# A change to a kernel

A Trainium2 kernel in raw Bass. Each change is traced through the code before it is run; then its result is given, and at the end why.

## The inputs

From the reference program:

~~~python
D_MODEL = 2048
BATCH = 1
SEQ = 256
DEPTH = 2
GRID_W = 64
HEAD_DIM = 128
A_HEADS = 8
A_KV_HEADS = 2
B_HEADS = 4
B_Q_LORA = 512
B_KV_LORA = 256
B_NOPE = 128
B_ROPE = 64
B_V = 128
C_HEADS = 4
WIN_ROWS = 8
WIN_COLS = 16
D_MIX = A_HEADS * HEAD_DIM + B_HEADS * B_V + C_HEADS * HEAD_DIM
Q_BLOCK = 128
ROPE_THETA = 10000.0
NORM_EPS = 1e-6
IN_SPLITS = (
    A_HEADS * HEAD_DIM,
    A_KV_HEADS * HEAD_DIM,
    A_KV_HEADS * HEAD_DIM,
    A_HEADS * HEAD_DIM,
    B_Q_LORA,
    B_KV_LORA,
    B_ROPE,
    B_HEADS * B_V,
    C_HEADS * HEAD_DIM,
    C_HEADS * HEAD_DIM,
    C_HEADS * HEAD_DIM,
    C_HEADS * HEAD_DIM,
)
D_IN = sum(IN_SPLITS)
DEPTH_2 = 1
MIX_WIDTH = D_MODEL
NSA_HEAD_DIM = 64
NSA_HEADS = (MIX_WIDTH // 2) // NSA_HEAD_DIM
NSA_KV_HEADS = max(1, NSA_HEADS // 4)
NSA_GROUP = NSA_HEADS // NSA_KV_HEADS
NSA_WIDTH = NSA_HEADS * NSA_HEAD_DIM
NSA_KV_WIDTH = NSA_KV_HEADS * NSA_HEAD_DIM
CMP_LEN = 32
CMP_STRIDE = 16
CMP_HIDDEN = 128
EPS = 1e-6
def setup_inputs(seed=0):
    out = dict(first_inputs(seed))
    for name, value in second_inputs(seed + 1).items():
        if name != "x":
            out[name + "_2"] = value
    return out
def setup_inputs(seed=0):
    import zlib
    import numpy as np
    out = dict(_drawn_inputs(seed))
    spreads = {}
    factors = {'b_q_norm': 2.673,
     'b_ada_2': 7.85,
     'g_norm_mix_2': 8.0,
     'g_norm_ffn_2': 26.553,
     'g_norm_final_2': 8.058,
     'cmp_pe_k_2': 8.0,
     'cmp_pe_v_2': 43.693,
     'cmp_k_w1_2': 3.299,
     'cmp_k_w2_2': 3.147,
     'g_nsa_out_2': 64.0,
     'g_ret_out_2': 8.0,
     'peer_u_2': 2.669}
    for name, (base, spread) in spreads.items():
        noise = np.random.default_rng([zlib.crc32(name.encode()), seed]).standard_normal(out[name].shape)
        drawn = base * np.exp(spread * noise) if base else spread * noise
        out[name] = __import__('jax').numpy.asarray(drawn.astype(out[name].dtype))
    for name, factor in factors.items():
        out[name] = (out[name] * factor).astype(out[name].dtype)
    return out
~~~

## The kernel

This version passes the check below. Parts that the changes do not touch are left out, as marked.

~~~python
from contextlib import ExitStack
import numpy as np
import concourse.bass as bass
from concourse import mybir
P = 128
F32 = mybir.dt.float32
F32R = mybir.dt.float32r
BF16 = mybir.dt.bfloat16
U32 = mybir.dt.uint32
ALU = mybir.AluOpType
ACT = mybir.ActivationFunctionType
AX = mybir.AxisListType.X
SEQ, DM = 256, 2048
T = SEQ // P
KD = DM // P
LAYERS = 2
HD = 128
# ... lines 18 to 20 left out
NSA_HEADS, NSA_D = 16, 64
CMP_LEN, CMP_STRIDE = 32, 16
NCMP = (SEQ - CMP_LEN) // CMP_STRIDE + 1
# ... lines 24 to 26 left out
MODS = 6
R = 4
UNIT = 2048
TM_G, FM_G, LAT_G, WO_G = 6, 6, 1, 4
LAYER_G = TM_G + FM_G + LAT_G + WO_G
TM2_G, FM2_G, CMP_G, WQ_G = 3, 10, 1, 4
G_TM2 = LAYERS * LAYER_G
G_FM2 = G_TM2 + TM2_G
G_CMP = G_FM2 + FM2_G
G_WO2 = G_CMP + CMP_G
G_WQ = G_WO2 + WO_G
G_EXP = G_WQ + WQ_G
PARTS = 4
PART = KEYS // PARTS
PART_G = PART // R
EXPERT_ORDER = ("U0", "U1", "V0", "U2", "V1", "U3", "V2", "V3")
G_OF = {name: G_EXP + i * PART_G for i, name in enumerate(EXPERT_ORDER)}
HALVED = "V2"
PASS_G = PART_G // 2
GROUPS = G_EXP + len(EXPERT_ORDER) * PART_G
BATCH = 8
# ... lines 48 to 50 left out
ADA_TM, ADA_FM, ADA_WO = 20, 20, 16
# ... lines 52 to 55 left out
A_WO2 = A_FM2 + ADA_FM2
assert A_WO2 + ADA_WO2 == ADA_UNITS
MOD_CUTS = (0, A_TM2 // 2, A_WO2 // 2, ADA_UNITS // 2)
A_Q, A_K, A_V, B_CQ, C_V, B_CKV, B_KR, TM_W = 0, 1024, 1280, 1536, 2048, 2560, 2816, 3072
# ... lines 60 to 100 left out
class Steps:
    def __init__(self, eng, sem):
        self.eng, self.sem, self.base, self.n = eng, sem, 0, 0
    def region(self, base):
        self.base, self.n = base, 0
    def __call__(self, ins):
        ins.then_inc(self.sem, 1)
# ... lines 108 to 114 stand in the diff
ACTS = WL + 2 * UNIT
GATE_PARTS = 3
TOKEN_COLS = 128
def block(nc, stream, ada, cond, small, const1, const2, decays, keys, nbr_bias, g_post, g_final, x, out):
# ... lines 119 to 121 left out
    def sem(name):
        return ctx.enter_context(nc.semaphore(name))
    with ctx:
        X = sb("X", [P, T, DM])
# ... lines 126 to 128 left out
        mod = sb("mod", [P, MODS * KD])
        mod_parts = sb("mod_parts", [P, ADA_UNITS])
        gsc = sb("gsc", [P, 2, KD])
        stat = sb("stat", [P, 384])
# ... lines 133 to 148 left out
        hh, hl = hhl[:, :, 0, :], hhl[:, :, 1, :]
        wh, wl = sb("wh", [P, 2, UNIT], F32R), sb("wl", [P, 2, UNIT], F32R)
        act_e = [sb("act0", [P, PART, SEQ]), sb("act1", [P, PART, SEQ])]
        ps = ctx.enter_context(nc.psum_tensor("ps", [P, 8, 512], F32))
        def area(at, *dims, buf=BIG):
            n = int(np.prod(dims))
            v = buf[:, at:at + n]
            if len(dims) == 1:
                return v
            names = "abcd"[:len(dims)]
            spec = "p (" + " ".join(names) + ") -> p " + " ".join(names)
            return v.rearrange(spec, **dict(zip(names, dims)))
# ... lines 161 to 166 left out
        Xn = area(ACTS, T, DM)
        hT = area(ACTS + 6144, KD, SEQ)
        Y = area(ACTS, T, DM)
        crow = area(256, 2, ADA_UNIT)
        PT = area(ACTS, T, TM_W)
        PF = area(ACTS + 6144, FM_C, SEQ)
        OT = PF[:, 0:KD, :]
# ... lines 174 to 186 left out
        gpost = area(ACTS + 6144 + KD * SEQ, DM)
        lsquares = area(ROT, T, 512)
# ... lines 189 to 199 left out
        OT2 = [PF2[:, NQ:NQ + 8, :], PF2[:, RG:RG + 8, :]]
# ... lines 201 to 238 left out
        ss2, rstd2 = stat[:, 0:2], stat[:, 2:4]
# ... lines 240 to 242 left out
        ms2 = stat[:, 140:142]
        gw = area(144, T, NGATE, buf=stat)
        cmx, crs = stat[:, 240:272], stat[:, 272:304]
# ... lines 246 to 251 stand in the diff
        a_ready = [sem(f"a_ready{s}") for s in range(2)]
        a_used = sem("a_used")
        loaded, cond_ready = sem("loaded"), sem("cond_ready")
# ... lines 255 to 261 stand in the diff
        ht_full, ht_done = sem("ht_full"), sem("ht_done")
        mod_sum, mod_done = sem("mod_sum"), sem("mod_done")
        dve_step, pool_step = sem("dve_step"), sem("pool_step")
        qss_done, qrs_done = sem("qss_done"), sem("qrs_done")
        qk_ready, tr_full, tr_done, lt_done = sem("qk_ready"), sem("tr_full"), sem("tr_done"), sem("lt_done")
        lat_done, qpe_ready, kpe_full, kpe_done = sem("lat_done"), sem("qpe_ready"), sem("kpe_full"), sem("kpe_done")
# ... lines 268 to 271 left out
        yrs_done = sem("yrs_done")
        pe_passed, pool_passed, dve_passed = sem("pe_passed"), sem("pool_passed"), sem("dve_passed")
# ... lines 274 to 284 left out
        g1_full = sem("g1_full")
# ... lines 286 to 289 left out
        hh_done, hl_done = sem("hh_done"), sem("hl_done")
        nh_done, nl_done = sem("nh_done"), sem("nl_done")
# ... lines 292 to 297 left out
        TM_N = TM_G + WO_G
        N_TM2 = LAYERS * TM_N
        N_WO2 = N_TM2 + TM2_G
        N_FM = LAYERS * FM_G * R
        N_WQ = N_FM + FM2_G * R
        N_U = N_WQ + WQ_G * R
# ... lines 304 to 306 left out
        def _(sp):
# ... lines 308 to 319 left out
            for t in range(T):
                sp.wait_ge(fin_ready, t + 1)
                sp.dma_start(out[0, t * P:(t + 1) * P, :], X[:, t, :]).then_inc(out_done, 16)
            sp.wait_ge(out_done, 16 * T)
        @blk.tensor
        def _(pe):
# ... lines 326 to 328 left out
            def settle():
                pe.sem_inc(pe_passed, 1)
            def keep_awake(n, bank):
                for _ in range(n):
# ... lines 333 to 341 stand in the diff
                        for kk in range(4):
                            w, k = slice(kk * 512, kk * 512 + cols), 4 * s + kk
                            first, end = k == 0, k == KD - 1
                            o = ps[:, 2 * pair + t, 0:cols]
                            mm(o, hh[:, k, tok], wh[:, s % 2, w], start=first, stop=False)
# ... lines 347 to 356 stand in the diff
                    last = mm(ps[:, 4 + c, 0:SEQ], wl[:, c % 2, w], hh[:, k, :], start=False, stop=(k == KD - 1),
                              skip_group_check=True)
                last.then_inc(unit_done, 1)
            def up_narrow(g, c, n):
# ... lines 361 to 363 left out
                for k in range(KD):
                    w = slice(k * P, (k + 1) * P)
                    mm(o, wh[:, c % 2, w], hh[:, k, :], start=(k == 0), stop=False)
                    mm(o, wh[:, c % 2, w], hl[:, k, :], start=False, stop=False)
# ... lines 368 to 392 stand in the diff
                    for c in range(R):
                        up(l * LAYER_G + i + TM_G, c, l * FM_C + i * R + c)
# ... lines 395 to 411 left out
                def scores(j):
                    i, pair = j // 2, 2 * (j % 2)
# ... lines 414 to 476 left out
                for j in range(ROUNDS):
                    i, pair, buf = j // 2, 2 * (j % 2), j % 2
# ... lines 479 to 498 left out
                                      start=(kt == 0), stop=(kt == 1))
# ... lines 500 to 514 stand in the diff
                    last = mm(ps[:, 4, t * NGATE:(t + 1) * NGATE], hT[:, k, t * P:(t + 1) * P],
                              c2("w_gate", KD, NGATE)[:, k, :], start=(k == 0), stop=(k == KD - 1))
# ... lines 517 to 521 left out
            pe.wait_ge(fm_free, N_WQ + R)
# ... lines 523 to 617 left out
            for kind in range(2):
# ... lines 619 to 622 left out
                for c in range(8):
                    for t in range(T):
                        src = (onsa[:, t * NSA_HEADS + 2 * c:t * NSA_HEADS + 2 * c + 2, :].rearrange("p a b -> p (a b)")
# ... lines 626 to 631 left out
            def gate_row(j, bank):
                for k in range(KD):
                    last = mm(ps[:, bank + k // 4, (k % 4) * P:(k % 4 + 1) * P],
                              mod[:, j * KD + k:j * KD + k + 1].to_broadcast([P, P]), ident, start=True, stop=True)
                return last
# ... lines 637 to 647 stand in the diff
                for j in range(BATCH):
                    at = (j % 4) * TOKEN_COLS
# ... lines 650 to 652 left out
            def up_quarter(q):
                g0, n0 = G_OF[f"U{q}"], N_U + q * PART
# ... lines 655 to 699 left out
            def down_halves(q):
                pe.wait_ge(g_used, (q + 1) * PART)
                pe.wait_ge(fm_free, N_U + PARTS * PART + R)
                for p in range(2):
                    g0, n0 = G_OF[HALVED] + p * PASS_G, (q + 1) * PART + p * PASS_G * R
# ... lines 705 to 707 left out
                    def slots(i, first, end):
                        for c in range(R):
                            batch(i * R + (n0 + c), c % 2, 4 * (c % 2) + 2 * (1 - p))
                            down_half_unit(i + g0, c, p, first and c == 0, end and c == R - 1)
                    slots(0, True, False)
# ... lines 713 to 722 stand in the diff
                for j in range(16):
# ... lines 724 to 744 left out
        def _(act):
# ... lines 746 to 767 stand in the diff
                    act.wait_ge(unit_done, g * R + (c - 1))
                return f(blocks(wh[:, c % 2, :], cols), blocks(ring[:, c, :], cols), ACT.Copy)
            def next_high(g, c, free=False, cols=512):
                high(g + (c + 1) // R, (c + 1) % R, free, cols).then_inc(hi_done, 1)
            def rows_slots(dst, g, col, pair, free=False, cols=512, after=512):
                for c in range(R):
                    next_high(g, c, free and c == 0, cols if c < R - 1 else after)
                rows_out(dst, g, col, pair, cols)
            def rows_out(dst, g, col, pair, cols=512):
                act.wait_ge(unit_done, g * R + R)
                f(dst[:, :, bass.ds(col, cols)], ps[:, 2 * pair:2 * pair + 2, 0:cols], ACT.Copy).then_inc(tm_free, 1)
# ... lines 779 to 786 left out
            def half_out(dst, g, c, chunk):
                act.wait_ge(unit_done, g * R + (c + 1))
                f(dst[:, chunk, :], ps[:, 4 + c, SEQ:2 * SEQ], ACT.Copy).then_inc(half_done, 1)
            def shape(dst, n, chunk, func):
                act.wait_ge(fm_free, n + (R + 1))
                act.sem_inc(act_passed, 1)
# ... lines 793 to 797 left out
            with act.Fori(0, LAYERS) as l:
# ... lines 799 to 812 stand in the diff
                for j in range(FM_C - 1):
# ... lines 814 to 820 left out
                for b in range(0, 5, 2):
                    act.wait_ge(tr_full, 8 * l + (b + 1))
                    f(qkT[:, 2 * b:2 * b + 2, :], ps[:, b, :], ACT.Copy).then_inc(tr_done, 1)
                def exps(j):
                    i, buf = j // 2, j % 2
                    act.wait_ge(nb_done, ROUNDS * l + (j + 1))
                    scale = {0: HD ** -0.5, 1: HD ** -0.5, 2: (HD + 64) ** -0.5, 3: 1.0}[i]
                    for h in range(2):
                        for t in range(T):
                            o = prob[buf][:, h, t, :]
                            src = o if i == 3 else ps[:, 2 * buf + h, t * SEQ:(t + 1) * SEQ]
                            last = f(o, src, ACT.Exp, scale=scale, bias=nb[:, buf, 2 * h + t:2 * h + t + 1],
                                     accum_out=rs[:, buf, 2 * h + t:2 * h + t + 1])
# ... lines 834 to 839 left out
                act.wait_ge(unit_done, gl * R + 3)
                f(knT, ps[:, 4:6, :], ACT.Copy).then_inc(lat_done, 1)
                act.wait_ge(unit_done, gl * R + 4)
                f(vB, ps[:, 6:8, :], ACT.Copy).then_inc(lat_done, 1)
                act.sem_inc(hi_done, R)
                for j in range(ROUNDS):
                    act.wait_ge(t_full, ROUNDS * l + (j + 1))
                    f(probT[j % 2], ps[:, 4:6, :], ACT.Copy).then_inc(pt_done, 1)
                    if j < ROUNDS - 2:
                        exps(j + 2)
# ... lines 850 to 870 stand in the diff
            f(gw, ps[:, 4, 0:T * NGATE], ACT.Sigmoid).then_inc(gw_done, 1)
# ... lines 872 to 896 left out
            def nexps(i):
                act.wait_ge(n_nb, i + 1)
                for t in range(T):
                    for r in range(4):
                        p = nprob[i % 2][:, r, 0:P] if t == 0 else nprob[i % 2][:, r, P:3 * P]
                        j = 4 * t + r
                        last = f(p, p, ACT.Exp, scale=NSA_D ** -0.5, bias=nb[:, i % 2, j:j + 1],
                                 accum_out=rs[:, i % 2, j:j + 1])
# ... lines 905 to 912 left out
            for i in range(2):
                act.wait_ge(n_pv, 8 + i + 1)
                src = ps[:, 4:6, :].rearrange("p b (r t e) -> p t (b r) e", r=2, t=T)
# ... lines 916 to 918 left out
            for c in range(8):
                act.wait_ge(ot_full, c // 2 + 1)
                f(OT2[0][:, c, :], ps[:, c // 2, (c % 2) * SEQ:(c % 2 + 1) * SEQ], ACT.Copy,
                  scale=c2("g_nsa")[:, c:c + 1]).then_inc(ot_done, 1)
# ... lines 923 to 935 stand in the diff
                f(stage_h[:, c % 2, :], act_e[q % 2][:, chunk, :], ACT.Copy).then_inc(hi_done, 1)
            def high_pair(g, c, chunk):
                high(g, c)
                f(pairs[c % 2][:, 0, :, :], act_e[0][:, bass.ds(chunk, 2), :], ACT.Copy).then_inc(hi_done, 1)
            def down_halves(q):
                for p in range(2):
                    g0 = G_OF[HALVED] + p * PASS_G
# ... lines 943 to 1039 left out
            for t in range(T):
                f(squares[:, t, :], X[:, t, :], ACT.Square, accum_out=ss2[:, t:t + 1]).then_inc(fss_done, 1)
        @blk.gpsimd
        def _(pool):
            steps = Steps(pool, pool_step)
            pl = nc.gpsimd
            def rsqrt(parts, mean, out_ap, signal):
                pool.sem_inc(pool_passed, 1)
                for o, src, n in parts:
                    steps(pl.tensor_scalar(o, src, 1.0 / n, EPS, ALU.mult, ALU.add))
# ... lines 1050 to 1056 stand in the diff
                    for h in range(2):
                        pool.wait_ge(a_used, (first + i) * 2 + (h + 1))
                        pool.sem_inc(pool_passed, 1)
                        pool.dma_start(aring[:, h, :], ada[first + i, h]).then_inc(a_ready[h], 16)
            pool.dma_start(area(C1, CONST1_W), const1).then_inc(c1_ready, 16)
            pool.wait_ge(loaded, 32)
            with pool.Fori(0, LAYERS) as l:
# ... lines 1064 to 1070 left out
                pool.wait_ge(unit_done, l * (LAYER_G * R) + (TM_G + FM_G) * R)
                pool.sem_inc(pool_passed, 1)
# ... lines 1073 to 1076 left out
                pl.tensor_tensor(nb8, nb8, c1("nbr")[:, None, :].to_broadcast([P, 8, SEQ]), ALU.add).then_inc(bias_masked, 1)
                pool.wait_ge(o_done, ROUNDS * (l + 1))
                pool.sem_inc(pool_passed, 1)
                pool.dma_start(gpost, g_post[l]).then_inc(gpost_ready, 16)
# ... lines 1081 to 1091 stand in the diff
            pool.dma_start(area(C2, CONST2_W), const2).then_inc(c2_ready, 16)
            pl.memset(kcz, 0.0).then_inc(zeroed, 1)
            rstd_of(LAYERS, sq_done, prs_done)
            modulation(A_TM2 // 2, ADA_TM2 + ADA_FM2)
            pool.wait_ge(unit_done, G_CMP * R)
            for w in range(2):
                pl.memset(cmp_in[w], 0.0).then_inc(zeroed, 1)
            pl.memset(kz, 0.0).then_inc(zeroed, 1)
# ... lines 1100 to 1102 left out
            pool.wait_ge(nss_done, 1)
            rsqrt([(hs, hs, NSA_D)], hs, cw, nrs_done)
# ... lines 1105 to 1111 stand in the diff
            rsqrt([(ms2, ss2, DM)], ms2, rstd2, frs_done)
        @blk.vector
        def _(dve):
            v = nc.vector
            st = Steps(dve, dve_step)
# ... lines 1117 to 1140 stand in the diff
                return tt(blocks(wl[:, c % 2, :], cols), blocks(ring[:, c, :], cols), blocks(wh[:, c % 2, :].bitcast(F32), cols),
                          ALU.subtract)
            def next_low(g, c, cols=512):
                low(g + (c + 1) // R, (c + 1) % R, cols).then_inc(lo_done, 1)
            def column_sum(dst, n, c, chunk):
                dve.wait_ge(half_done, n + 1)
                tt(dst[:, chunk, :], dst[:, chunk, :], ps[:, 4 + c, 0:SEQ], ALU.add).then_inc(fm_free, 1)
            def modulation(first, j):
                h = j % 2
                dve.wait_ge(a_ready[h], first * 16 + 16 * (j // 2 + 1))
                w = aring[:, h, :]
                stt(w, w, 1.0, crow[:, h, :], ALU.mult, ALU.mult,
                    accum_out=mod_parts[:, bass.ds(first * 2 + j, 1)]).then_inc(a_used, 1)
            def take_modulation(part):
                first, end = MOD_CUTS[part], MOD_CUTS[part + 1]
                cols = slice(first, end)
                pair = mod_parts[:, 2 * first:2 * end].rearrange("p (a b) -> p a b", b=2)
# ... lines 1158 to 1175 left out
            dve.wait_ge(loaded, 32)
            dve.sem_inc(tm_free, 2)
# ... lines 1178 to 1183 stand in the diff
                st.region(l * DVE_STEPS)
                st(v.tensor_copy(gcol, g_pre[:, l, :]))
# ... lines 1186 to 1189 left out
                for b in range(8):
                    dve.wait_ge(nh_done, l * 8 + (b + 1))
                    for k in (2 * b, 2 * b + 1):
# ... lines 1193 to 1205 stand in the diff
                        modulation(l_ada + (TM_G // 2 - 1) * R, j)
                def squares_of(t):
# ... lines 1208 to 1310 left out
                for j in range(ROUNDS):
                    if j < ROUNDS - 1:
                        normalise(j + 1)
                    else:
                        low(gl + LAT_G, 0).then_inc(lo_done, 1)
                    if j < ROUNDS - 2:
                        maxima(j + 2)
                    dve.wait_ge(pv_full, ROUNDS * l + (j + 1))
                    heads = slice(2 * j, 2 * j + 2)
# ... lines 1320 to 1336 stand in the diff
            take_modulation(0)
            dve.wait_ge(mod_done, 1)
            def scales(a, j):
# ... lines 1340 to 1348 stand in the diff
                    for h in (2 * c, 2 * c + 1):
# ... lines 1350 to 1365 left out
            for w, chunk in ((0, KC), (1, VC)):
                dve.wait_ge(zeroed, w + 2)
                for half in range(2):
                    rows = slice(half * 64, half * 64 + 64)
                    for gp in range(2):
                        for a in range(2):
                            src = PF2[rows, chunk + gp, :].rearrange("p (n b) -> p b n", b=16)[:, :, a:a + NCMP]
# ... lines 1373 to 1477 left out
            v.tensor_reduce(hs[:, 0:16], sq16, AX, ALU.add).then_inc(nss_done, 1)
            dve.wait_ge(nrs_done, 2)
            tt(yret, yret, cw[:, 0:16].unsqueeze(2).to_broadcast([P, 16, HD]), ALU.mult).then_inc(n_normed, 1)
            dve.wait_ge(shaped, LAYERS * GATE_CHUNKS + 8)
            for c in range(8):
                dve.wait_ge(ot_full, 4 + c // 2 + 1)
                stt(OT2[1][:, c, :], ps[:, 4 + c // 2, (c % 2) * SEQ:(c % 2 + 1) * SEQ], c2("g_ret")[:, c:c + 1],
# ... lines 1485 to 1514 stand in the diff
                    column_sum(qP, N_WQ + j - 1, (j - 1) % R, j - 1)
# ... lines 1516 to 1608 left out
            def halves(row):
                return row.rearrange("p t (a two) -> p t a two", two=2)
# ... lines 1611 to 1833 left out
    half = n // 2
# ... lines 1835 to 1909 left out
~~~

## The check

Each version is built for the chip and then run in the instruction-level simulator with its race detector on. The run must end, and the outputs must be finite and agree with the reference within bounds. A version can fail by a data race, a semaphore race, a deadlock, NaN or inf, wrong values, a read of memory that it has not written, or a refusal by the build. The simulator fills memory that was never written with NaN and refuses most reads of bytes that still belong to an earlier tile. The race detector takes semaphore waits and drains, with what follows from them, as order. Queue order serves between TensorE's matmuls and transposes, except in the row-tile case below; on another engine it does not order a compute instruction's write after an earlier compute instruction's read, whatever the distance. It also counts as data races, when nothing orders them, two engines on one PSUM bank and 32-partition quadrant, reads included; two matmuls from different row tiles of one tiling mode into one bank and quadrant; and two Pool instructions in which different Q7 cores both read or both write the same 16 partitions, the cores being counted from each operand's start partition. A wait on an engine's compute instruction covers its earlier compute instructions. Most reads of SBUF or PSUM bytes last written under another tensor's name are refused, padding included.

## Change 1, to the kernel above

~~~diff
--- before.py
+++ after.py
@@ -108,7 +108,7 @@
         self.n += 1
     def done(self):
         self.eng.wait_ge(self.sem, self.base + self.n)
-DVE_STEPS, POOL_STEPS = 60, 7
+DVE_STEPS, POOL_STEPS = 58, 8
 HH = 4672
 WH = HH + 2 * KD * SEQ
 WL = WH + 2 * UNIT
@@ -246,6 +246,8 @@
         cw = stat[:, 304:336]
         hs = stat[:, 336:368]
         ypart, yhalf = area(368, T, WO_G, buf=stat), area(376, T, 2, buf=stat)
+        xs = stat[:, 380:382]
+        grow = area(ACTS + 6144 + KD * SEQ, DM)
         gcol, glat = gsc[:, 0, :], gsc[:, 1, 0:6]
         w_ready = [sem(f"w_ready{s}") for s in range(R)]
         unit_done = sem("unit_done")
@@ -255,7 +257,8 @@
         c1_ready, bias_ready, gpost_ready = sem("c1_ready"), sem("bias_ready"), sem("gpost_ready")
         bias_masked = sem("bias_masked")
         c_ready = sem("c_ready")
-        x_done = sem("x_done")
+        x_done, x_half, xg_done, grow_done = sem("x_done"), sem("x_half"), sem("xg_done"), sem("grow_done")
+        ysq_done, ylast_sq, yg_done = sem("ysq_done"), sem("ylast_sq"), sem("yg_done")
         tm_free, fm_free = sem("tm_free"), sem("fm_free")
         half_done, shaped, act_passed = sem("half_done"), sem("shaped"), sem("act_passed")
         sq_done, prs_done, xn_done = sem("sq_done"), sem("prs_done"), sem("xn_done")
@@ -333,9 +336,19 @@
                     mm(ps[:, bank, 0:P], ident, ident, start=True, stop=True)
             def split(g, c):
                 pe.wait_ge(lo_done, g * R + (c + 1))
-            def rows_group(g, n, pair, cols=512):
+            def operand_part(use, part):
+                pe.wait_ge(hl_done, use * 4 + (part + 1))
+                settle()
+            def norm_part(l, part):
+                pe.wait_ge(nl_done, l * 8 + 2 * (part + 1))
+                settle()
+            def rows_group(g, n, pair, cols=512, use=None, layer=None):
                 pe.wait_ge(tm_free, n + 1)
                 for s in range(R):
+                    if use is not None:
+                        operand_part(use, s)
+                    if layer is not None:
+                        norm_part(layer, s)
                     split(g, s)
                     for t in range(T):
                         tok = slice(t * P, (t + 1) * P)
@@ -347,10 +360,12 @@
                             mm(o, hh[:, k, tok], wl[:, s % 2, w], start=False, stop=False)
                             last = mm(o, hl[:, k, tok], wh[:, s % 2, w], start=False, stop=end)
                     last.then_inc(unit_done, 1)
-            def up(g, c, n):
+            def up(g, c, n, use=None):
                 pe.wait_ge(fm_free, n + 1)
                 split(g, c)
                 for k in range(KD):
+                    if use is not None and k % 4 == 0:
+                        operand_part(use, k // 4)
                     w = slice(k * P, (k + 1) * P)
                     mm(ps[:, 4 + c, :], wh[:, c % 2, w], hhl[:, k, :, :].rearrange("p a b -> p (a b)"), start=(k == 0), stop=False,
                        skip_group_check=True)
@@ -368,25 +383,20 @@
                     last = mm(o, wl[:, c % 2, w], hh[:, k, :], start=False, stop=(k == KD - 1))
                 last.then_inc(unit_done, 1)
             def prenorm(i):
-                pe.wait_ge(xn_done, T * (i + 1))
                 for b in range(8):
+                    if b % 2 == 0:
+                        pe.wait_ge(xn_done, i * 8 + (b + 2))
                     for kk in range(2):
                         k = 2 * b + kk
                         for t in range(T):
                             last = pe.transpose(ps[:, b, kk * SEQ + t * P:kk * SEQ + (t + 1) * P],
                                                 Xn[:, t, k * P:(k + 1) * P], ident)
                     last.then_inc(ht_full, 1)
-            def operand(use):
-                pe.wait_ge(hl_done, use * 2 + 2)
-                settle()
             pe.wait_ge(loaded, 32)
             with pe.Fori(0, LAYERS) as l:
                 prenorm(l)
-                pe.wait_ge(nl_done, l * 8 + 8)
-                settle()
-                with pe.Fori(0, TM_G // 2 - 1) as i:
-                    for p in range(2):
-                        rows_group(l * LAYER_G + i * 2 + p, l * TM_N + i * 2 + p, p)
+                for i in range(TM_G - 2):
+                    rows_group(l * LAYER_G + i, l * TM_N + i, i % 2, layer=None if i else l)
                 for p, cols in ((0, 512), (1, TM_END)):
                     rows_group(l * LAYER_G + (TM_G - 2 + p), l * TM_N + (TM_G - 2 + p), p, cols)
                 with pe.Fori(0, FM_G) as i:
@@ -500,15 +510,12 @@
                     last.then_inc(pv_full, 1)
                 keep_awake(14, 4)
                 pe.wait_ge(o_done, ROUNDS * (l + 1))
-                operand(l)
-                with pe.Fori(0, WO_G // 2) as i:
-                    for p in range(2):
-                        rows_group(l * LAYER_G + i * 2 + (TM_G + FM_G + LAT_G + p), l * TM_N + i * 2 + (TM_G + p), p)
-                keep_awake(64, 7)
+                for i in range(WO_G):
+                    rows_group(l * LAYER_G + (TM_G + FM_G + LAT_G + i), l * TM_N + (TM_G + i), i % 2, use=None if i else l)
+                keep_awake(40, 7)
             prenorm(LAYERS)
-            operand(LAYERS)
             for i in range(TM2_G):
-                rows_group(G_TM2 + i, N_TM2 + i, i % 2)
+                rows_group(G_TM2 + i, N_TM2 + i, i % 2, use=None if i else LAYERS)
             pe.wait_ge(c2_ready, 16)
             for t in range(T):
                 for k in range(KD):
@@ -637,11 +644,10 @@
             pe.wait_ge(mod_done, 2)
             gate_row(2, 4).then_inc(g1_full, 1)
             keep_awake(9, 0)
-            operand(LAYERS + 1)
             for i in range(WO_G):
-                rows_group(G_WO2 + i, N_WO2 + i, i % 2)
+                rows_group(G_WO2 + i, N_WO2 + i, i % 2, use=None if i else LAYERS + 1)
             pe.wait_ge(tm_free, N_WO2 + WO_G + 1)
-            keep_awake(54, 0)
+            keep_awake(24, 0)
             prenorm(LAYERS + 1)
             def batch(n, b, bank):
                 pe.wait_ge(hot_done, n + 1)
@@ -713,10 +719,8 @@
                     with pe.Fori(1, PASS_G - 1) as i:
                         slots(i, False, False)
                     slots(PASS_G - 1, False, True)
-            operand(LAYERS + 2)
-            with pe.Fori(0, WQ_G) as i:
-                for c in range(R):
-                    up(i + G_WQ, c, i * R + (N_WQ + c))
+            for j in range(WQ_G * R):
+                up(G_WQ + j // R, j % R, N_WQ + j, use=None if j else LAYERS + 2)
             pe.wait_ge(fm_free, N_U + R)
             pe.wait_ge(keys_ready, 16)
             for t in range(T):
@@ -746,22 +750,27 @@
             def f(o, i, func, **kw):
                 return nc.scalar.activation(o, i, func, **kw)
             def square_sums(i):
-                for t in range(T):
-                    act.wait_ge(x_done, T * i + (t + 1))
-                    f(Xn[:, t, :], X[:, t, :], ACT.Square, accum_out=ss2[:, t:t + 1]).then_inc(sq_done, 1)
-            def prenorm(i, scale, shift):
-                square_sums(i)
-                for b in range(1, 8, 2):
+                act.wait_ge(x_done, T * i + 1)
+                f(Xn[:, 0, :], X[:, 0, :], ACT.Square, accum_out=ss2[:, 0:1]).then_inc(sq_done, 1)
+                for half in range(2):
+                    act.wait_ge(x_half if half == 0 else x_done, i + 1 if half == 0 else T * i + 2)
+                    cols = slice(half * (DM // 2), (half + 1) * (DM // 2))
+                    f(Xn[:, 1, cols], X[:, 1, cols], ACT.Square, accum_out=xs[:, half:half + 1]).then_inc(sq_done, 1)
+            def prenorm(i, use, scale, shift):
+                for part in range(4):
+                    b = 2 * part + 1
                     act.wait_ge(ht_full, 8 * i + (b + 1))
                     for kk in range(2):
                         k = 2 * b + kk
                         f(hT[:, k, :], ps[:, b, kk * SEQ:(kk + 1) * SEQ], ACT.Identity, scale=scale(k),
                           bias=shift(k)).then_inc(ht_done, 1)
-            def halves(src):
-                return [src[:, 0:8, :], src[:, 8:16, :]]
+                    act.wait_ge(ht_done, KD * (use - LAYERS) // 2 + 4 * (part + 1))
+                    f(hh[:, 4 * part:4 * part + 4, :], hT[:, 4 * part:4 * part + 4, :], ACT.Copy).then_inc(hh_done, 1)
+            def quarters(src):
+                return [src[:, 4 * part:4 * part + 4, :] for part in range(4)]
             def high_operand(parts):
-                for half in range(2):
-                    f(hh[:, half * 8:half * 8 + 8, :], parts[half], ACT.Copy).then_inc(hh_done, 1)
+                for part in range(4):
+                    f(hh[:, 4 * part:4 * part + 4, :], parts[part], ACT.Copy).then_inc(hh_done, 1)
             def high(g, c, free=False, cols=512):
                 act.wait_ge(w_ready[c], 16 * (g + 1))
                 if not free:
@@ -799,14 +808,16 @@
                 square_sums(l)
                 for b in range(8):
                     act.wait_ge(ht_full, l * 8 + (b + 1))
+                    if b == 4:
+                        next_high(l * LAYER_G, 0, True)
                     for k in (2 * b, 2 * b + 1):
                         ins = f(hh[:, k, :], ps[:, b, (k % 2) * SEQ:(k % 2 + 1) * SEQ], ACT.Copy, scale=gcol[:, k:k + 1])
                     ins.then_inc(nh_done, 1)
-                for p in range(2):
-                    rows_slots(PT, l * LAYER_G + p, p * 512, p, free=p == 0)
-                with act.Fori(1, TM_G // 2 - 1) as i:
-                    for p in range(2):
-                        rows_slots(PT, l * LAYER_G + i * 2 + p, i * 1024 + p * 512, p)
+                for c in range(1, R):
+                    next_high(l * LAYER_G, c)
+                rows_out(PT, l * LAYER_G, 0, 0)
+                for i in range(1, TM_G - 2):
+                    rows_slots(PT, l * LAYER_G + i, i * 512, i % 2)
                 g = l * LAYER_G + (TM_G - 2)
                 rows_slots(PT, g, (TM_G - 2) * 512, 0, after=TM_END)
                 rows_slots(PT, g + 1, (TM_G - 1) * 512, 1, cols=TM_END)
@@ -850,21 +861,26 @@
                 gw0 = l * LAYER_G + (TM_G + FM_G + LAT_G)
                 high(gw0, 0).then_inc(hi_done, 1)
                 act.wait_ge(o_done, ROUNDS * (l + 1))
-                high_operand(halves(OT))
+                high_operand(quarters(OT))
                 for i in range(WO_G):
                     g = l * LAYER_G + (TM_G + FM_G + LAT_G + i)
                     for c in range(R):
                         next_high(g, c)
-                    act.wait_ge(unit_done, g * R + R)
-                    pair = ps[:, 2 * (i % 2):2 * (i % 2) + 2, :]
-                    f(Y[:, :, i * 512:(i + 1) * 512], pair, ACT.Copy)
-                    for t in range(T):
-                        last = f(lsquares[:, t, 0:512], pair[:, t, :], ACT.Square, accum_out=ypart[:, t, i:i + 1])
-                    last.then_inc(tm_free, 1)
+                        if i and c < T:
+                            act.wait_ge(tm_free, l * TM_N + (TM_G + i + 2))
+                            f(lsquares[:, c, 0:512], Y[:, c, (i - 1) * 512:i * 512], ACT.Square,
+                              accum_out=ypart[:, c, i - 1:i]).then_inc(ysq_done, 1)
+                    if i < WO_G - 1:
+                        rows_out(Y, g, i * 512, i % 2)
+                act.wait_ge(unit_done, g * R + R)
+                for t in range(T):
+                    if t:
+                        act.wait_ge(yg_done, 5 * l + 4)
+                    f(lsquares[:, t, 0:512], ps[:, 2 + t, :], ACT.Square,
+                      accum_out=ypart[:, t, WO_G - 1:WO_G]).then_inc(tm_free if t else ylast_sq, 1)
+            square_sums(LAYERS)
             act.wait_ge(gsc_done, 1)
-            prenorm(LAYERS, lambda k: gsc[:, 0, k:k + 1], lambda k: mod[:, k:k + 1])
-            act.wait_ge(ht_done, KD)
-            high_operand(halves(hT))
+            prenorm(LAYERS, LAYERS, lambda k: gsc[:, 0, k:k + 1], lambda k: mod[:, k:k + 1])
             for i in range(TM2_G):
                 rows_slots(PT2, G_TM2 + i, i * 512, i % 2)
             act.wait_ge(gates_full, 1)
@@ -923,13 +939,27 @@
             act.wait_ge(n_normed, 2)
             high(G_WO2, 0).then_inc(hi_done, 1)
             act.wait_ge(ot_done, 16)
-            high_operand(OT2)
+            high_operand([OT2[0][:, 0:4, :], OT2[0][:, 4:8, :], OT2[1][:, 0:4, :], OT2[1][:, 4:8, :]])
             for i in range(WO_G):
-                rows_slots(Y, G_WO2 + i, i * 512, i % 2)
+                for c in range(R):
+                    next_high(G_WO2 + i, c)
+                    if i == 0 and c == 0:
+                        act.wait_ge(g1_full, 1)
+                        act.wait_ge(hl_done, (LAYERS + 2) * 4)
+                        f(grow.rearrange("p (a b) -> p a b", a=4), ps[:, 4:8, :], ACT.Copy).then_inc(grow_done, 1)
+                    if i and c >= R - T:
+                        t = c - (R - T)
+                        act.wait_ge(xg_done, i)
+                        f(lsquares[:, t, 0:512], X[:, t, (i - 1) * 512:i * 512], ACT.Square,
+                          accum_out=ypart[:, t, i - 1:i]).then_inc(sq_done, 1)
+                if i < WO_G - 1:
+                    rows_out(Y, G_WO2 + i, i * 512, i % 2)
+            act.wait_ge(x_done, T * (LAYERS + 2))
+            for t in range(T):
+                f(lsquares[:, t, 0:512], X[:, t, (WO_G - 1) * 512:DM], ACT.Square,
+                  accum_out=ypart[:, t, WO_G - 1:WO_G]).then_inc(sq_done, 1)
             act.wait_ge(gsc_done, 2)
-            prenorm(LAYERS + 1, lambda k: gsc[:, 1, k:k + 1], lambda k: mod[:, 3 * KD + k:3 * KD + k + 1])
-            act.wait_ge(ht_done, KD * 2)
-            high_operand(halves(hT))
+            prenorm(LAYERS + 1, LAYERS + 2, lambda k: gsc[:, 1, k:k + 1], lambda k: mod[:, 3 * KD + k:3 * KD + k + 1])
             def high_v(g, c, q):
                 high(g, c)
                 chunk = (g - G_OF[f"V{q}"]) * R + c
@@ -1050,7 +1080,16 @@
                 steps.done()
                 pl.tensor_tensor(out_ap, mean, power[:, 0:mean.shape[-1]], ALU.pow).then_inc(signal, 1)
             def rstd_of(i, wait_sem, signal):
-                pool.wait_ge(wait_sem, T * (i + 1))
+                pool.wait_ge(wait_sem, 3 * (i + 1))
+                pool.sem_inc(pool_passed, 1)
+                steps(pl.tensor_tensor(ss2[:, 1:2], xs[:, 0:1], xs[:, 1:2], ALU.add))
+                steps.done()
+                rsqrt([(ms2, ss2, DM)], ms2, rstd2, signal)
+            def group_squares(signal):
+                steps(pl.tensor_tensor(yhalf, ypart[:, :, 0:2], ypart[:, :, 2:4], ALU.add))
+                steps.done()
+                steps(pl.tensor_tensor(ss2, yhalf[:, :, 0], yhalf[:, :, 1], ALU.add))
+                steps.done()
                 rsqrt([(ms2, ss2, DM)], ms2, rstd2, signal)
             def modulation(first, n):
                 with pool.Fori(0, n // 2) as i:
@@ -1081,11 +1120,7 @@
                 modulation(l * (ADA_LAYER // 2) + (ADA_TM + ADA_FM) // 2, ADA_WO)
                 pool.wait_ge(tm_free, l * TM_N + (TM_N + 2))
                 pool.sem_inc(pool_passed, 1)
-                steps(pl.tensor_tensor(yhalf, ypart[:, :, 0:2], ypart[:, :, 2:4], ALU.add))
-                steps.done()
-                steps(pl.tensor_tensor(ss2, yhalf[:, :, 0], yhalf[:, :, 1], ALU.add))
-                steps.done()
-                rsqrt([(ms2, ss2, DM)], ms2, rstd2, yrs_done)
+                group_squares(yrs_done)
                 assert steps.n == POOL_STEPS, steps.n
             steps.region(LAYERS * POOL_STEPS)
             pool.wait_ge(x_done, T * (LAYERS + 1))
@@ -1105,7 +1140,9 @@
             pool.wait_ge(nss_done, 2)
             rsqrt([(hs[:, 0:16], hs[:, 0:16], HD)], hs[:, 0:16], cw[:, 0:16], nrs_done)
             modulation(A_WO2 // 2, ADA_WO2)
-            rstd_of(LAYERS + 1, sq_done, prs_done)
+            pool.wait_ge(sq_done, 3 * (LAYERS + 1) + T * WO_G)
+            pool.sem_inc(pool_passed, 1)
+            group_squares(prs_done)
             pool.wait_ge(a_used, ADA_UNITS + 2)
             pool.dma_start(side, keys).then_inc(keys_ready, 16)
             pool.wait_ge(fss_done, T)
@@ -1117,24 +1154,37 @@
             tt, ts, stt = v.tensor_tensor, v.tensor_scalar, v.scalar_tensor_tensor
             def normed(i):
                 dve.wait_ge(prs_done, i + 1)
-                for t in range(T):
-                    ts(Xn[:, t, :], X[:, t, :], rstd2[:, t:t + 1], None, ALU.mult).then_inc(xn_done, 1)
-            def prenorm(i, scale, shift):
+                for block in range(4):
+                    cols = slice(block * 512, (block + 1) * 512)
+                    for t in range(T):
+                        ts(Xn[:, t, cols], X[:, t, cols], rstd2[:, t:t + 1], None, ALU.mult).then_inc(xn_done, 1)
+            def prenorm(i, use, scale, shift):
                 normed(i)
-                for b in range(0, 8, 2):
+                def shifted(part):
+                    b = 2 * part
                     dve.wait_ge(ht_full, 8 * i + (b + 1))
                     for kk in range(2):
                         k = 2 * b + kk
                         o, src = hT[:, k, :], ps[:, b, kk * SEQ:(kk + 1) * SEQ]
                         ts(o, src, scale(k), shift(k), ALU.mult, ALU.add).then_inc(ht_done, 1)
-            def halves(src):
-                return [src[:, 0:8, :], src[:, 8:16, :]]
+                parts = quarters(hT)
+                shifted(0)
+                for part in range(4):
+                    if part < 3:
+                        shifted(part + 1)
+                    low_part(parts[part], use, part)
+                dve.wait_ge(hl_done, use * 4 + 4)
+                dve.sem_inc(dve_passed, 1)
+            def quarters(src):
+                return [src[:, 4 * part:4 * part + 4, :] for part in range(4)]
+            def low_part(src, use, part):
+                k = slice(4 * part, 4 * part + 4)
+                dve.wait_ge(hh_done, use * 4 + (part + 1))
+                tt(hl[:, k, :], src, hh[:, k, :].bitcast(F32), ALU.subtract).then_inc(hl_done, 1)
             def low_operand(parts, use):
-                for half in range(2):
-                    k = slice(half * 8, half * 8 + 8)
-                    dve.wait_ge(hh_done, use * 2 + (half + 1))
-                    tt(hl[:, k, :], parts[half], hh[:, k, :].bitcast(F32), ALU.subtract).then_inc(hl_done, 1)
-                dve.wait_ge(hl_done, use * 2 + 2)
+                for part in range(4):
+                    low_part(parts[part], use, part)
+                dve.wait_ge(hl_done, use * 4 + 4)
                 dve.sem_inc(dve_passed, 1)
             def low(g, c, cols=512):
                 dve.wait_ge(hi_done, g * R + (c + 1))
@@ -1178,6 +1228,7 @@
             dve.sem_inc(fm_free, 4)
             dve.sem_inc(a_used, 2)
             dve.sem_inc(x_done, 2)
+            dve.sem_inc(x_half, 1)
             dve.wait_ge(c_ready, 1)
             dve.wait_ge(c1_ready, 16)
             with dve.Fori(0, LAYERS) as l:
@@ -1193,13 +1244,15 @@
                         ins = stt(hl[:, k, :], ps[:, b, (k % 2) * SEQ:(k % 2 + 1) * SEQ], gcol[:, k:k + 1],
                                   hh[:, k, :].bitcast(F32), ALU.mult, ALU.subtract)
                     ins.then_inc(nl_done, 1)
+                    if b == 3:
+                        next_low(l * LAYER_G, 0)
                 dve.wait_ge(nl_done, l * 8 + 8)
                 dve.sem_inc(dve_passed, 1)
                 l_ada = l * (ADA_LAYER // 2)
-                with dve.Fori(0, TM_G // 2 - 1) as i:
-                    for j in range(2 * R):
-                        next_low(l * LAYER_G + i * 2 + j // R, j % R)
-                        modulation(l_ada + i * R, j)
+                for j in range((TM_G - 2) * R):
+                    if j:
+                        next_low(l * LAYER_G + j // R, j % R)
+                    modulation(l_ada, j)
                 for j in range(2 * R):
                     next_low(l * LAYER_G + (TM_G - 2 + j // R), j % R, TM_END if R - 1 <= j < 2 * R - 1 else 512)
                     if j < R:
@@ -1320,17 +1373,32 @@
                     tt(OT[:, heads, :].rearrange("p h k -> p (h k)"), ps[:, 6 + j % 2, :],
                        PF[:, heads, :].rearrange("p h k -> p (h k)"), ALU.mult).then_inc(o_done, 1)
                 dve.wait_ge(o_done, ROUNDS * (l + 1))
-                low_operand(halves(OT), l)
-                with dve.Fori(0, WO_G // 2) as i:
-                    for j in range(2 * R):
-                        next_low(l * LAYER_G + i * 2 + (TM_G + FM_G + LAT_G + j // R), j % R)
-                        modulation(l_ada + i * R + (ADA_TM + ADA_FM) // 2, j)
+                low_operand(quarters(OT), l)
+                g0 = l * LAYER_G + (TM_G + FM_G + LAT_G)
+                def columns(group):
+                    return slice(group * 512, (group + 1) * 512)
+                for j in range(WO_G * R):
+                    next_low(g0 + j // R, j % R)
+                    modulation(l_ada + (ADA_TM + ADA_FM) // 2, j)
+                    i, c = j // R, j % R
+                    if i and c == R - 2:
+                        if i == 1:
+                            dve.wait_ge(gpost_ready, 16 * l + 16)
+                        dve.wait_ge(ysq_done, 2 * (3 * l + i))
+                        w = columns(i - 1)
+                        tt(Y[:, :, w], Y[:, :, w], gpost[:, w].unsqueeze(1).to_broadcast([P, T, 512]), ALU.mult).then_inc(yg_done, 1)
+                w = columns(WO_G - 1)
+                dve.wait_ge(unit_done, (g0 + WO_G) * R)
+                tt(Y[:, 1, w], ps[:, 3, :], gpost[:, w], ALU.mult).then_inc(yg_done, 1)
+                dve.wait_ge(ylast_sq, l + 1)
+                tt(Y[:, 0, w], ps[:, 2, :], gpost[:, w], ALU.mult).then_inc(yg_done, 1)
                 dve.wait_ge(yrs_done, l + 1)
-                dve.wait_ge(gpost_ready, 16 * l + 16)
-                for t in range(T):
-                    st(stt(Y[:, t, :], Y[:, t, :], rstd2[:, t:t + 1], gpost, ALU.mult, ALU.mult))
-                    st.done()
-                    tt(X[:, t, :], X[:, t, :], Y[:, t, :], ALU.add).then_inc(x_done, 1)
+                dve.wait_ge(yg_done, 5 * l + 5)
+                dve.sem_inc(dve_passed, 1)
+                stt(X[:, 0, :], Y[:, 0, :], rstd2[:, 0:1], X[:, 0, :], ALU.mult, ALU.add).then_inc(x_done, 1)
+                for half in range(2):
+                    w = slice(half * (DM // 2), (half + 1) * (DM // 2))
+                    stt(X[:, 1, w], Y[:, 1, w], rstd2[:, 1:2], X[:, 1, w], ALU.mult, ALU.add).then_inc(x_done if half else x_half, 1)
                 dve.wait_ge(x_done, T * l + 2 * T)
                 assert st.n == DVE_STEPS, st.n
             st.region(LAYERS * DVE_STEPS)
@@ -1340,9 +1408,7 @@
                 stt(gsc[:, a, :], mod[:, j * KD:(j + 1) * KD], 1.0, g_pre[:, LAYERS + a, :], ALU.add, ALU.mult).then_inc(gsc_done, 1)
                 dve.wait_ge(gsc_done, a + 1)
             scales(0, 1)
-            prenorm(LAYERS, lambda k: gsc[:, 0, k:k + 1], lambda k: mod[:, k:k + 1])
-            dve.wait_ge(ht_done, KD)
-            low_operand(halves(hT), LAYERS)
+            prenorm(LAYERS, LAYERS, lambda k: gsc[:, 0, k:k + 1], lambda k: mod[:, k:k + 1])
             with dve.Fori(0, TM2_G) as i:
                 for c in range(R):
                     next_low(i + G_TM2, c)
@@ -1485,30 +1551,34 @@
                     PF2[:, RG + c, :], ALU.mult, ALU.mult).then_inc(ot_done, 1)
             low(G_WO2, 0).then_inc(lo_done, 1)
             dve.wait_ge(ot_done, 16)
-            low_operand(OT2, LAYERS + 1)
-            with dve.Fori(0, WO_G // 2) as i:
-                for j in range(2 * R):
-                    next_low(i * 2 + (G_WO2 + j // R), j % R)
-                    modulation(i * R + A_WO2 // 2, j)
+            low_operand([OT2[0][:, 0:4, :], OT2[0][:, 4:8, :], OT2[1][:, 0:4, :], OT2[1][:, 4:8, :]], LAYERS + 1)
+            for j in range(WO_G * R):
+                next_low(G_WO2 + j // R, j % R)
+                modulation(A_WO2 // 2, j)
+                i, c = j // R, j % R
+                if i and c == 1:
+                    w = slice((i - 1) * 512, i * 512)
+                    dve.wait_ge(tm_free, N_WO2 + i + 2)
+                    dve.wait_ge(grow_done, 1)
+                    st(tt(Y[:, :, w], Y[:, :, w], grow[:, w].unsqueeze(1).to_broadcast([P, T, 512]), ALU.mult))
+                    st.done()
+                    tt(X[:, :, w], X[:, :, w], Y[:, :, w], ALU.add).then_inc(xg_done, 1)
+            w = slice((WO_G - 1) * 512, DM)
+            dve.wait_ge(unit_done, (G_WO2 + WO_G) * R)
+            for t in range(T):
+                st(tt(Y[:, t, w], ps[:, 2 + t, :], grow[:, w], ALU.mult))
+            st.done()
+            tt(X[:, :, w], X[:, :, w], Y[:, :, w], ALU.add).then_inc(x_done, T)
             take_modulation(2)
             dve.wait_ge(mod_done, 3)
             scales(1, 4)
-            dve.wait_ge(tm_free, N_WO2 + WO_G + 2)
-            dve.wait_ge(g1_full, 1)
-            row = ps[:, 4:8, :].rearrange("p a b -> p (a b)")
-            for t in range(T):
-                st(tt(Y[:, t, :], Y[:, t, :], row, ALU.mult))
-                st.done()
-                tt(X[:, t, :], X[:, t, :], Y[:, t, :], ALU.add).then_inc(x_done, 1)
             dve.wait_ge(x_done, T * (LAYERS + 2))
-            prenorm(LAYERS + 1, lambda k: gsc[:, 1, k:k + 1], lambda k: mod[:, 3 * KD + k:3 * KD + k + 1])
+            prenorm(LAYERS + 1, LAYERS + 2, lambda k: gsc[:, 1, k:k + 1], lambda k: mod[:, 3 * KD + k:3 * KD + k + 1])
             def low_v(g, c, q):
                 low(g, c)
                 chunk = (g - G_OF[f"V{q}"]) * R + c
                 tt(stage_l[:, c % 2, :], act_e[q % 2][:, chunk, :], stage_h[:, c % 2, :].bitcast(F32),
                    ALU.subtract).then_inc(lo_done, 1)
-            dve.wait_ge(ht_done, KD * 2)
-            low_operand(halves(hT), LAYERS + 2)
             for j in range(WQ_G * R):
                 next_low(G_WQ + j // R, j % R)
                 if j:
~~~

### Trace

1. The diff, hunk by hunk.
- `DVE_STEPS` goes 60 to 58 and `POOL_STEPS` 7 to 8.
- New `xs` (stat 380:382), `grow` (the bytes of `gpost`), and semaphores `x_half`, `xg_done`, `grow_done`, `ysq_done`, `ylast_sq`, `yg_done`.
- PE: `operand` becomes `operand_part`/`norm_part` inside `rows_group` and `up`; `prenorm` waits `xn_done` per column block; `keep_awake` counts shrink.
- PE: WQ becomes an unrolled `up` with `use=LAYERS + 2` on its first unit, bank 4.
- ACT: `square_sums` splits token tile 1 into halves; `prenorm` copies `hh` quarters between its `ht_done` waits; layer WO squares use `lsquares` and banks 2, 3; WO2 writes `grow` and squares X.
- Pool: `rstd_of` adds `xs`; `group_squares` is used twice.
- DVE: `normed` runs by column block; `prenorm` interleaves `shifted` and `low_part`; residual updates run by group, with counts on `yg_done`, `xg_done`, `x_half`, `x_done`.

2. Step counts. Each layer loses two `st(stt(Y...))`, so 60 − 2 = 58. Pool gains one `steps(...)` in `rstd_of`, so 7 + 1 = 8. `xs` at 380:382 follows `yhalf` at 376:380, inside 384 columns. These agree.

3. Can `square_sums(l+1)` overwrite Y, since `Xn` and `Y` share `ACTS`? ACT writes `Xn[:, 0, :]` after `x_done` T(l+1)+1, which follows the X update that read `Y[:, 0, :]`. The first half of `Xn[:, 1]` waits `x_half` l+2 (1 initial, one per layer), after `Y[:, 1, 0:1024]` was read; the second waits the second `x_done`. `sq_done` gains 3 per call, and Pool waits `3 * (i + 1)`. Ordered.

4. Layer prenorm. `xn_done` gains 2 per 512-column block, 8 per use; PE at b=0 waits 8i+2, which covers k 0..3. `norm_part(l, 0)` waits `nl_done` 8l+2, so banks 0, 1 have been read by both engines before group 0 writes them. Group 1 (banks 2, 3) follows all four parts. DVE's `next_low` at b=3 needs the high part ACT issues at b=4, before ACT waits for anything from DVE there. No cycle.

5. Layer WO. Group i−1 evacuated means `tm_free` = l·TM_N + TM_G + i + 2, the value ACT waits for. `ysq_done` gains 6 per layer; DVE at group i waits 6l+2i. `yg_done` gains 3, then 1 (bank 3), then 1 (bank 2); ACT waits 5l+4 before reading bank 3, and DVE waits `ylast_sq` before bank 2. ACT and DVE therefore never share bank 2 or 3. `tm_free` gains 3 + 1 = 4, as before. PE's next write to bank 2 is a transpose behind `xn_done`, behind these reads. Closed.

6. `prenorm(LAYERS, LAYERS, ...)`, the first use of the new scheme. ACT, part 0: wait `ht_full` 8i+2, write hT k=2,3 with `.then_inc(ht_done, 1)` each, then `act.wait_ge(ht_done, KD * (use - LAYERS) // 2 + 4 * (part + 1))`, which is 4 on a semaphore starting at 0. DVE: `shifted(0)` adds 2 (k=0,1); then, with part 0, `shifted(part + 1)` runs before `low_part(parts[part], use, part)`, adding 2 more (k=4,5).

Which increments can make 4? One set is ACT's two plus DVE's first two. Another is DVE's four from `shifted(0)` and `shifted(1)`. Does anything hold `shifted(1)` behind ACT's wait? Its only wait is `ht_full` 8i+3, given by PE, and PE's transposes of b=2 wait only for `xn_done`. DVE first depends on ACT at `low_part(0)` (`hh_done`), which is after `shifted(1)`. So nothing orders those increments with ACT's wait.

Does ACT's own queue close the gap? The copy `f(hh[:, 4 * part:4 * part + 4, :], hT[...])` reads k=2,3, written by the immediately preceding ACT instructions. Issue order on ACT is not completion, and the check grants queue order only to TensorE. With DVE's four counted, the wait proves nothing about ACT's two writes. The old wait, `act.wait_ge(ht_done, KD)`, needed all 16 increments and had a single meaning. The suspicion stands: a wait that different increments can meet.

7. Part 1, same call: the wait is 8. DVE may have run `shifted(0)`, `(1)` and, after `hh_done` 1, `shifted(2)`, giving 6, with ACT's first 2 making 8 and part 1's two still in flight. Part 2 repeats it at 12. Part 3 waits 16, the full total, and is unambiguous. Three of four waits are ambiguous, and again in the second call at 20, 24, 28.

8. TM2 banks. Group 0 writes banks 0, 1 after `hl_done` 4·2+1 = 9; DVE's bank 0 read precedes on its engine, and ACT's bank 1 read is covered through `hh_done`. This place holds.

9. WO2. `grow` is written by ACT after `g1_full` and `hl_done` (LAYERS+2)·4 = 16, so `OT2` has been consumed, and DVE reads it after `grow_done`. `tm_free` ends at N_WO2+5; PE waits for N_WO2+WO_G+1 = N_WO2+5 and then touches only bank 0. `sq_done` reaches 9 + 8 = 17, Pool's wait. DVE supplies `xg_done` i at c=1, and ACT waits for it at c=2, so there is no cycle. `.then_inc(x_done, T)` adds 2 on a compute instruction; the Trainium skill's overview says compute semaphores increment by 1. Whether a build enforces that is not shown, so the point does not decide. The bytes at `ROT` are defined in left-out lines.

10. WQ. `up(G_WQ, 0, N_WQ, use=LAYERS + 2)` at k=0 waits `hl_done` 4·4+1 = 17, then writes all of `ps[:, 4, :]`. Bank 4 still holds transposes b=4, read by DVE in `shifted(2)`. DVE order is `shifted(0)`, `shifted(1)`, `low_part(0)` giving 17, then `shifted(2)`. Does another wait hold PE? `fm_free` N_WQ+1 was already met at `pe.wait_ge(fm_free, N_WQ + R)`, and `lo_done` for that unit comes from the last `next_low` of WO2. Neither orders PE behind `shifted(2)`. The Trainium skill's PSUM page says two engines on one bank and quadrant collide without arbitration. Banks 5 to 7 are safe, since unit 0 passes all four parts first. This is a second fault, a data race on bank 4, later in the program.

11. Weighing. Step 6 is a fault of structure: `ht_done` has two incrementing engines and partial waits, with DVE's run-ahead unordered against ACT's wait. It is reached in the prenorm after the layers. Step 10 is an equally firm PSUM race, but it is reached only after attention and WO2. The first failure should be the semaphore race on `ht_done`, with a data race the alternative if the detector reports the hT read or bank 4 instead.

Verdict before the run: it fails with a semaphore race (chance of passing: 4 in 100).

### Result

The version failed with a semaphore race.

~~~text
SemaphoreRace: Activation (I-7743) waits for semaphore $131 ht_done >= 4, which can be met by DVE (I-11126) (incremented it to 1), DVE (I-11127) (incremented it to 2), Activation (I-7740) (incremented it to 3), Activation (I-7741) (incremented it to 4) and also by DVE (I-11126) (incremented it to 1), DVE (I-11127) (incremented it to 2), DVE (I-11129) (incremented it to 5), DVE (I-11130) (incremented it to 6): on hardware the wait may pass after either.
~~~

## Trying a fix

Steps 6 and 7 found this: Activation's `ht_done >= 4` is met by DVE I-11126, I-11127 with Activation I-7740, I-7741, or by the DVE pair with DVE I-11129, I-11130. Separate counts per writing engine would give each wait one meaning; for step 10's bank 4 race PE can be put behind `shifted(2)`.

~~~diff
--- before.py
+++ after.py
@@ -263,5 +263,5 @@
         half_done, shaped, act_passed = sem("half_done"), sem("shaped"), sem("act_passed")
         sq_done, prs_done, xn_done = sem("sq_done"), sem("prs_done"), sem("xn_done")
-        ht_full, ht_done = sem("ht_full"), sem("ht_done")
+        ht_full, ht_done, act_ht_done = sem("ht_full"), sem("ht_done"), sem("act_ht_done")
         mod_sum, mod_done = sem("mod_sum"), sem("mod_done")
         dve_step, pool_step = sem("dve_step"), sem("pool_step")
@@ -720,4 +720,5 @@
                         slots(i, False, False)
                     slots(PASS_G - 1, False, True)
+            pe.wait_ge(ht_done, KD // 2 + 6)
             for j in range(WQ_G * R):
                 up(G_WQ + j // R, j % R, N_WQ + j, use=None if j else LAYERS + 2)
@@ -764,6 +765,7 @@
                         k = 2 * b + kk
                         f(hT[:, k, :], ps[:, b, kk * SEQ:(kk + 1) * SEQ], ACT.Identity, scale=scale(k),
-                          bias=shift(k)).then_inc(ht_done, 1)
-                    act.wait_ge(ht_done, KD * (use - LAYERS) // 2 + 4 * (part + 1))
+                          bias=shift(k)).then_inc(act_ht_done, 1)
+                    act.wait_ge(ht_done, KD * (use - LAYERS) // 4 + 2 * (part + 1))
+                    act.wait_ge(act_ht_done, KD * (use - LAYERS) // 4 + 2 * (part + 1))
                     f(hh[:, 4 * part:4 * part + 4, :], hT[:, 4 * part:4 * part + 4, :], ACT.Copy).then_inc(hh_done, 1)
             def quarters(src):
~~~

Each semaphore now has one incrementing engine, eight per use, so both ACT waits name fixed writes while DVE may still run ahead. PE's wait for 14 is the sixth DVE write of the second use, the last read of bank 4, and needs nothing from WQ. The main risks are a left-out wait on the old `ht_done` total of 16 or 32, which would hang, and a hidden fault in the WO2 or later lines. Chance of passing: 77 in 100.

The patched version failed with a data race.

~~~text
RaceCondition: Single-core race (core 0)
WRITE(BIG) without proper synchronization with prior op WRITE(BIG) which is Activation instruction #619, but this WRITE is only synchronized with Activation instructions through #618.
Prior Instruction I-8180 : ACT Activation wait:S[xg_done]>=3 out=[dt.float32@BIG_set+33856:[[37440, 128], [1, 512]], dt.float32@stat_set+374:[[384, 128], [1, 1]]] in=[dt.float32@X_set+3072:[[4096, 128], [1, 512]], 0, 1, 0] func=ActivationFunctionType.Square  update:S[sq_done]++1
Current Instruction I-8183 : ACT Activation out=[dt.float32@BIG_set+33856:[[37440, 128], [1, 512]], dt.float32@stat_set+375:[[384, 128], [1, 1]]] in=[dt.float32@X_set+3584:[[4096, 128], [1, 512]], 0, 1, 0] func=ActivationFunctionType.Square  update:S[sq_done]++1
~~~

### A second try, on top of the first

The first fault is gone: the run passes the `ht_done` waits and shows one it hid. I-8180 writes `lsquares[:, 1, :]` at 33856 from X at 3072, the square for i = 3, c = 3; I-8183 writes the same bytes from X at 3584, in the loop change 1 adds after `act.wait_ge(x_done, T * (LAYERS + 2))`. At c = 3 the square follows `next_high`, so the `x_done` wait covers ACT only through that copy, #618, and not #619. Earlier groups are followed by further high copies whose units ACT waits for; layer WO squares at c = 0, 1 likewise. ACT needs its own count: three `square_sums` give 9, three groups 6 more, so `sq_done` 15 proves I-8180 complete.

~~~diff
--- before.py
+++ after.py
@@ -958,4 +958,5 @@
                     rows_out(Y, G_WO2 + i, i * 512, i % 2)
             act.wait_ge(x_done, T * (LAYERS + 2))
+            act.wait_ge(sq_done, 3 * (LAYERS + 1) + T * (WO_G - 1))
             for t in range(T):
                 f(lsquares[:, t, 0:512], X[:, t, (WO_G - 1) * 512:DM], ACT.Square,
~~~

Only ACT increments `sq_done`, and all 15 increments come earlier in its own order, so the wait has one meaning and cannot hang. It puts both `lsquares` rows behind their previous writes. Pool's wait for 17 is unchanged. What remains uncertain is the part the run had not reached: the second split prenorm, PE's `ht_done` wait for 14 before WQ, and left-out lines that may rely on old totals or on bytes of `ROT` and `grow`. Chance of passing: 73 in 100.

The patched version passed the check.

The pass confirms both repairs together: each `ht_done` count now proves particular writes, and ACT's `sq_done` wait orders `lsquares`. Both keep `shifted(part + 1)` ahead of `low_part`. In the printed lines nothing reads the squares that ACT leaves in `lsquares` here; only the sums in `ypart` are used. The `sq_done` wait therefore removes the write race that the check reports, and changes no value that the printed lines read. PE's wait for 14 delays WQ's first unit until `shifted(2)`; no run tested that hunk alone. The second try's "passes the `ht_done` waits" holds only for the first split prenorm; the second came later. The patched version was not run on a chip.

## Why change 1 failed

A wait for a partial count proves an engine's write only if other increments cannot stand in for it. Where every increment is 1, as on `ht_done`, an increment that the wait did not count is safe only when it is ordered after the wait or after the increments counted; `shifted(1)` was ordered after neither. Before the change, both waits asked for all `KD` increments, which could be met in only one way.

The second fault follows from queue order, which the check grants only to TensorE. Two ACT writes of one `lsquares` row need a wait that covers the first, and `x_done` covered ACT only through an earlier copy.

On the chip, the bad wait leaves only ACT's own writes of k 2, 3 unproven before its copy reads them. The Trainium skill's vector page measured an unsynchronised same-engine read as stale, including one ScalarE operand case. This copy reads k 0, 1 first, so whether it would get stale data is not run.

The trace in hindsight. Step 6 decided it. Step 7's "after `hh_done` 1" is false: with `use` = LAYERS the wait is 2·4 + 1 = 9. Its counts 8 and 12 recompute correctly.

The result settles step 9's doubt about `.then_inc(x_done, T)`: the build accepted it, since the run reached the simulator. Step 9 checked the total of 17 on `sq_done` but did not ask what orders two ACT squares that share a row of `lsquares`; that was the second fault.

Step 10's bank 4 race was never reported. The patched version does not have it: PE waits for `ht_done` 14, the sixth DVE write of the second use, before the first WQ unit.

To carry over. When a wait asks for a partial count on a semaphore raised by two engines, check whether one engine can run ahead and supply the other's share of each count; if it can, the partial count does not show whose writes are done. When a scratch row is reused on one engine other than TensorE, check also that some wait covers its last write.
